# A change to a kernel

A Trainium2 kernel in Tile. Each change is traced through the code before it is run; then its result is given, and at the end why.

## The inputs

From the reference program:

~~~python
D_MODEL = 2048
BATCH = 1
SEQ = 256
DEPTH = 1
DEC_BATCH = 8
DEC_SEQ = 4
PAST_LEN = 2048
PAGE_SIZE = 128
MIX_WIDTH = D_MODEL
GLA_WIDTH = MIX_WIDTH // 2
HGRN_WIDTH = MIX_WIDTH - GLA_WIDTH
GLA_HEADS = 4
GLA_DK = GLA_WIDTH // 2 // GLA_HEADS
GLA_DV = GLA_WIDTH // GLA_HEADS
GLA_RANK = 16
GLA_TAU = 16.0
HGRN_EXPAND = 128
HGRN_HEADS = HGRN_WIDTH // HGRN_EXPAND
HGRN_DI = HGRN_WIDTH // HGRN_HEADS
D_FF = ((8 * D_MODEL // 3 + 255) // 256) * 256
CHUNK = 64
EPS = 1e-6
IN_SIZES = (GLA_HEADS * GLA_DK,
            GLA_HEADS * GLA_DK,
            GLA_WIDTH,
            GLA_RANK,
            GLA_WIDTH,
            HGRN_HEADS * HGRN_EXPAND,
            HGRN_HEADS * HGRN_EXPAND,
            HGRN_WIDTH,
            HGRN_WIDTH)
IN_WIDTH = sum(IN_SIZES)
kernel_name = "hymba_gla_hgrn2_macaron_step"
_drawn_inputs = setup_inputs
def setup_inputs(seed: int = 0) -> dict:
    key = jax.random.key(seed)
    ks = jax.random.split(key, 16)
    f32 = jnp.float32
    def nrm(k, shape, scale):
        return jax.random.normal(k, shape, f32) * scale
    return {
        "x_prompt": nrm(ks[0], (BATCH, SEQ, D_MODEL), 1.0),
        "x_sample": nrm(ks[1], (DEC_BATCH, DEC_SEQ, D_MODEL), 1.0),
        "state_gla": nrm(ks[2], (DEPTH, DEC_BATCH, GLA_HEADS, GLA_DK, GLA_DV), 1.0),
        "state_hgrn": nrm(ks[3], (DEPTH, DEC_BATCH, HGRN_HEADS, HGRN_EXPAND, HGRN_DI), 1.0),
        "norm_gains": 1.0 + nrm(ks[4], (DEPTH, 6, D_MODEL), 0.02),
        "ffn1_w_in": nrm(ks[5], (DEPTH, D_MODEL, 2 * D_FF), D_MODEL ** -0.5),
        "ffn1_w_out": nrm(ks[6], (DEPTH, D_FF, D_MODEL), D_FF ** -0.5),
        "ffn2_w_in": nrm(ks[7], (DEPTH, D_MODEL, 2 * D_FF), D_MODEL ** -0.5),
        "ffn2_w_out": nrm(ks[8], (DEPTH, D_FF, D_MODEL), D_FF ** -0.5),
        "mix_w_in": nrm(ks[9], (DEPTH, D_MODEL, IN_WIDTH), D_MODEL ** -0.5),
        "gla_w_gate_up": nrm(ks[10], (DEPTH, GLA_RANK, GLA_HEADS * GLA_DK), GLA_RANK ** -0.5),
        "gla_b_gate": nrm(ks[11], (DEPTH, GLA_HEADS * GLA_DK), 0.01),
        "gla_norm": 1.0 + nrm(ks[12], (DEPTH, GLA_DV), 0.02),
        "hgrn_gamma": nrm(ks[13], (DEPTH, HGRN_HEADS * HGRN_EXPAND), 0.1),
        "hgrn_norm": 1.0 + nrm(ks[14], (DEPTH, HGRN_DI), 0.02),
        "mix_w_out": nrm(ks[15], (DEPTH, MIX_WIDTH, D_MODEL), MIX_WIDTH ** -0.5),
    }
def setup_inputs(seed=0):
    import zlib
    import numpy as np
    out = dict(_drawn_inputs(seed))
    spreads = {}
    factors = {'gla_b_gate': 8.0, 'gla_norm': 5.893, 'hgrn_norm': 5.808}
    for name, (base, spread) in spreads.items():
        noise = np.random.default_rng([zlib.crc32(name.encode()), seed]).standard_normal(out[name].shape)
        drawn = base * np.exp(spread * noise) if base else spread * noise
        out[name] = __import__('jax').numpy.asarray(drawn.astype(out[name].dtype))
    for name, factor in factors.items():
        out[name] = (out[name] * factor).astype(out[name].dtype)
    return out
~~~

## The kernel

This version passes the check below. Parts that the changes do not touch are left out, as marked.

~~~python
import math
from contextlib import ExitStack
import concourse.bass as bass
import concourse.tile as tile
from concourse import mybir
from concourse.masks import make_identity
from concourse._compat import with_exitstack
F32 = mybir.dt.float32
F32R = mybir.dt.float32r
U8 = mybir.dt.uint8
AF = mybir.ActivationFunctionType
ALU = mybir.AluOpType
PSUM = bass.MemoryType.PSUM
P = 128
TP = 256
TS = 32
T = TP + TS
NB = 8
ST = 4
D = 2048
KT = D // P
DFF = 5632
CH = 512
NCH = DFF // CH
# ... lines 25 to 31 left out
class Weights:
    def __init__(self, tc, rawp, hlp):
# ... lines 34 to 37 left out
        self.behind = None
    def begin_extra(self, pool, units):
        self.extra, self.extra_units = pool, units
    def add(self, src):
        self.srcs.append(src)
# ... lines 43 to 66 left out
    def pieces(self, n):
        i = self.split
        raw = self.raws.pop(i)
# ... lines 70 to 83 left out
    def ahead(self, most=99):
        if self.behind is not None:
            ins, self.behind = self.behind, None
            with self.tc.issue_after(ins):
# ... lines 88 to 94 left out
    def next(self):
        if self.used >= self.split:
            self.ahead()
        p = self.parts.pop(self.used)
# ... lines 99 to 101 left out
def trunk_kernel(ctx, tc, x_prompt, x_sample, state_gla, state_hgrn, norm_gains, f1_in, f1_out, f2_in, f2_out,
                 mix_in, gla_up, gla_b, gla_norm, hgrn_gamma, hgrn_norm, mix_out, masks,
                 y_prompt, y_sample, sgp, shp, sgs, shs):
    nc = tc.nc
    V, S, G, PE = nc.vector, nc.scalar, nc.gpsimd, nc.tensor
    const = ctx.enter_context(tc.tile_pool(name="const", bufs=1))
    xpool = ctx.enter_context(tc.tile_pool(name="xpool", bufs=1))
    rawp = ctx.enter_context(tc.tile_pool(name="rawp", bufs=RAW_BUFS))
    hlp = ctx.enter_context(tc.tile_pool(name="hlp", bufs=HL_BUFS))
    mmp = ctx.enter_context(tc.tile_pool(name="mmp", bufs=5, space=PSUM))
    aux = ctx.enter_context(tc.tile_pool(name="aux", bufs=3, space=PSUM))
    sqp = ctx.enter_context(tc.tile_pool(name="sqp", bufs=2))
    colp = ctx.enter_context(tc.tile_pool(name="colp", bufs=2))
# ... lines 115 to 126 left out
    def act(out, in_, func, **kw):
        act_set(func)
        ins = S.activation(out, in_, func, **kw).ins
        order(ins, cur["load"])
        cur["users"].append(ins)
# ... lines 132 to 145 left out
    def ffn_ops():
        ops = [("in", 0, 1)]
        for c in range(1, NCH - 1):
            ops += [("in", c, 1), ("out", c - 1, 1)]
        return ops + [("in", NCH - 1, 1), ("out", NCH - 2, 2)]
    def ffn_units(w_in, w_out):
        for kind, c, n in ffn_ops():
            if kind == "in":
                block_units(w_in, c * CH, 0, KT)
                block_units(w_in, DFF + c * CH, 0, KT)
            else:
                for o in range(4):
                    block_units(w_out, o * 512, 4 * c, 4 * n)
    HORDER = [("hfq", 0), ("hi", 0), ("hfq", 1), ("hi", 1), ("hfq", 2), ("hfq", 3)]
    def wider(n):
        return {i for i in range(n - 44, n + 4) if i // 2 % 3 == (n + 2) // 2 % 3}
    ffn_units(f1_in[0], f1_out[0])
    mixer_start = len(W.srcs)
    mi = mix_in[0]
    for g in range(2):
        pair_units(mi, 256 * g, 512 + 256 * g, KT)
        block_units(mi, 1024 + 512 * g, 0, KT)
    for kind, g in HORDER:
        if kind == "hi":
            block_units(mi, 5136 + 512 * g, 0, KT)
        else:
            pair_units(mi, 4112 + 256 * g, 3088 + 256 * g, KT)
    for col in (2064, 2576, 6160, 6672):
        block_units(mi, col, 0, KT)
    for o in range(4):
        block_units(mix_out[0], o * 512, 0, KT)
    ffn2_start = len(W.srcs)
    ffn_units(f2_in[0], f2_out[0])
    ident = const.tile([P, P], F32, name="ident")
    make_identity(nc, ident)
    onesD = const.tile([P, P], F32, name="onesD")
    G.memset(onesD, 1.0 / D)
    epst = const.tile([P, 1], F32, name="epst")
    G.memset(epst, EPS)
    gate = const.tile([P, 3], F32, name="gate")
    prm = const.tile([P, 111], F32, name="prm")
    hg1 = const.tile([P, 2 * KT], F32, name="hg1")
# ... lines 188 to 193 stand in the diff
    x = [xpool.tile([P, T], F32, name=f"x{k}") for k in range(KT)]
    y = [xpool.tile([P, T], F32, name=f"y{k}") for k in range(KT)]
    xh = [xpool.tile([P, T], F32R, name=f"xh{k}") for k in range(KT)]
    xl = [xpool.tile([P, T], F32R, name=f"xl{k}") for k in range(KT)]
    rt = xpool.tile([P, T], F32, name="rt")
    rp = xpool.tile([P, T], F32, name="rp")
    acc = xpool.tile([P, T], F32, name="acc")
    def gain(i, k):
        return prm[:, i * KT + k:i * KT + k + 1]
    def split_to(parts, src, col):
        i1 = S.activation(parts[0], src, AF.Copy, scale=col).ins
        i2 = V.scalar_tensor_tensor(parts[1], src, col, parts[0].bitcast(F32), op0=ALU.mult, op1=ALU.subtract).ins
        return i1, i2
# ... lines 207 to 221 stand in the diff
        V.memset(xin[:, 2, :], 0.0)
        c = slice(j * TP, (j + 1) * TP)
        nc.sync.dma_start(xin[:, 0:2, :], x_prompt[0, :, c].rearrange("(t p) c -> p t c", p=P))
        nc.sync.dma_start(xin[0:TS, 2, :], x_sample[:, :, c].rearrange("b t c -> (b t) c"))
        xins.append(xin)
    load_x(0)
    W.load_row(0)
    W.load_row(1)
    load_x(1)
    W.load()
# ... lines 232 to 238 stand in the diff
            PE.matmul(ps[:, 0:P], onesD, onesD, start=True, stop=True)
    warm(7)
# ... lines 241 to 247 stand in the diff
            PE.transpose(tp[:, t * P:(t + 1) * P], xin[:, t, c], ident)
        PE.transpose(tp[:, TP:TP + P], xin[:, 2, c], ident)
        ins = split_to((xh[k], xl[k]), tp[:, 0:T], gain(0, k))
        with tc.issue_after(ins[0]), tc.issue_after(ins[1]):
            if k % 2:
# ... lines 253 to 258 stand in the diff
        with tc.issue_after(product[0]) if k >= FIRST else ExitStack():
            ins = x_tile(k)
        if k < 4:
            if k % 2 == 0:
                unit.append(W.pieces(2))
            with tc.issue_after(ins[0]), tc.issue_after(ins[1]):
                ins = next(unit[-1])
        if k % 2 == 1:
            if k >= 3:
# ... lines 268 to 275 stand in the diff
    warm(3)
    with tc.issue_after(ins[1]):
        V.tensor_scalar(hg1[:, 0:KT], prm[:, 16:32], 0.5, None, op0=ALU.mult)
        V.tensor_scalar(hg1[:, KT:], prm[:, 80:96], 0.5, None, op0=ALU.mult)
    def prm2():
        tp = auxtile("tp_prm2")
        PE.transpose(tp[:, 0:P], stage2, ident)
        V.tensor_copy(prm[:, 96:111], tp[:, 0:15])
    def lower_bounds():
        gam = prm[:, 100:108]
        V.tensor_tensor(lb, gam, gam, op=ALU.max)
        V.tensor_tensor(lb, gam, lb, op=ALU.subtract)
        act(lb, lb, AF.Exp)
        V.reciprocal(omlb, lb)
        V.tensor_tensor(omlb, lb, omlb, op=ALU.mult)
        V.tensor_tensor(lb, omlb, omlb, op=ALU.subtract)
        V.tensor_scalar(omlb, lb, -1.0, 1.0, op0=ALU.mult, op1=ALU.add)
    def sq_add(src, k, pool=0, late=KT, n=KT):
        sq = acc if k == 0 else sqp.tile([P, T], F32, name="sq", tag="sq")
        if k < late:
            ins = S.activation(sq, src, AF.Square).ins
        else:
            ins = V.tensor_tensor(sq, src, src, op=ALU.mult).ins
        if 0 < k < n:
            (G if k < pool else V).tensor_tensor(acc, acc, sq, op=ALU.add)
        return sq, ins
    def mean_cols(ms, parts, c0, c1, start):
        for i, part in enumerate(parts):
            for t, toks in enumerate(part):
                ins = PE.matmul(ms[:, c0 + t:c0 + t + 1], toks, onesD[:, 0:1], start=start and i + t == 0,
                                stop=i == len(parts) - 1, skip_group_check=True).ins
        rc = colp.tile([P, c1 - c0], F32, name="rc", tag="rc")
        act(rc, ms[:, c0:c1], AF.Sqrt, bias=epst)
        V.reciprocal(rc, rc)
        return rc, ins
    def spread(rc, name):
        ps = auxtile(name)
        for t in range(3):
            eye = ident if t < 2 else ident[:, P - TS:P]
            ins = PE.matmul(ps[:, t * P:min(t * P + P, T)], rc[:, t:t + 1].broadcast_to([P, P]), eye, start=t == 0,
                            stop=True, skip_group_check=True).ins
        return ps, ins
    def rstd(dst, part, name, tmps=None):
# ... lines 319 to 326 left out
        S.activation(t, r, AF.Square, scale=0.5 ** 0.5)
        S.activation(n, r, AF.Copy, scale=-1.0)
        V.scalar_tensor_tensor(t, ms[:, 0:T], EPS, t, op0=ALU.add, op1=ALU.mult)
        return V.scalar_tensor_tensor(dst, t, -1.5, n, op0=ALU.add, op1=ALU.mult).ins
    class PreNorm:
        def __init__(self, name, update, ahead, at):
            self.name, self.update, self.ahead, self.at, self.late = name, update, ahead, at, []
            self.tmps = None
        def tick0(self, k):
            for j in range(k + self.ahead, min(KT, k + self.ahead + 1)):
                self.split = self.update(j)
        def tick1(self, k):
            if k < 8:
                with tc.issue_after(self.split[0]), tc.issue_after(self.split[1]):
                    for j in (2 * k, 2 * k + 1):
                        sq_add(x[j], j)
            if k == self.at:
                ins = rstd(rt, acc, self.name, self.tmps and self.tmps())
                behind = [G.memset(gate[:, 0:1], 0.0).ins, V.tensor_copy(gate[:, 1:2], epst).ins,
                          S.activation(gate[:, 2:3], epst, AF.Copy).ins]
                self.behind = behind
                with ExitStack() as es:
                    for i in behind:
                        order(i, ins)
                        es.enter_context(tc.issue_after(i))
                    for f in self.late:
                        f()
    class Fill:
# ... lines 355 to 366 left out
        def products(self, mm, ps):
            self.ps = auxtile(self.name)
            n = 0
            for dst, parts in ((ps, self.tiles[0]), (self.ps[:, 0:T], self.tiles[1])):
                for k in range(EARLY):
                    for ready in mm(dst, k, parts[k], dst is not ps and k == EARLY - 1):
                        with ExitStack() as es:
                            if n >= self.some:
                                es.enter_context(tc.issue_after(self.mean if n < self.some + 5 else self.row))
# ... lines 376 to 379 left out
        def scaled(self):
            self.sum = sqp.tile([P, T], F32, name="fsum", tag="pn")
# ... lines 382 to 386 left out
    def post_norm(gcol, gnext, lasts, name, fill):
        parts = [[sq[:, c:c + P] for c in (0, P, T - P)] for sq in (acc, *(sq for sq, _ in lasts))]
        rc, fill.mean = mean_cols(auxtile(name), parts, 0, 3, True)
        if name != "postm":
            with tc.issue_after(lasts[-1][1]):
                W.ahead(1)
        def update(k):
            V.tensor_tensor(y[k], y[k], fill.scale[:, 0:T], op=ALU.mult)
            ins = V.scalar_tensor_tensor(x[k], y[k], gcol(k), x[k], op0=ALU.mult, op1=ALU.add).ins
            return *split_x(gnext, k), ins
        def go():
            fill.scale, fill.row = spread(rc, name + "s")
            for k in range(UPDATED):
                with ExitStack() as es:
                    if k == 1:
                        es.enter_context(tc.issue_after(ins[2]))
                    ins = update(k)
                if k == AHEAD:
                    W.behind = ins[0]
# ... lines 406 to 408 left out
    def block(name, nk, rhs, evac, width=512, tick=None, tail=1, hold=False, most=99, fill=None):
# ... lines 410 to 424 left out
        for u in range(nu - tail):
            w = ws.pop(0) if ws else W.next()
            for k in range(u * per, (u + 1) * per):
                if fill and k < UPDATED:
# ... lines 429 to 433 left out
                    with tc.issue_after(product[0]):
# ... lines 435 to 439 left out
                if tick is not None:
                    tick(k)
# ... lines 442 to 444 left out
        ws = [W.next() for _ in range(tail)]
        for f in range(nf):
            for k in range((nu - tail) * per, nk):
                mm(ws[k // per - (nu - tail)], f, k)
            evac(f, fill.total(ps[f][:, 0:T]) if fill and f == 0 else ps[f][:, 0:T])
        for k in range((nu - tail) * per, nk):
            if tick is not None:
                tick(k)
        if not hold:
            W.ahead()
    def xrhs(k):
        return xh[k], xl[k]
    def ffn(tag, gcol, gnext, pn, before, fill=None):
        final = gnext is None
        border = []
        with ExitStack() as pools:
            fp = pools.enter_context(tc.tile_pool(name=f"ffn{tag}", bufs=2))
            hid, final_tiles = {}, []
            def do_in(c):
                hh = fp.tile([P, 4, T], F32R, name=f"hh{tag}_{c}", tag="hh")
                hl = fp.tile([P, 4, T], F32R, name=f"hl{tag}_{c}", tag="hl")
                hid[c] = (hh, hl)
                gs = []
                def gate(g):
                    def run():
                        V.tensor_tensor(g, g, rt, op=ALU.mult)
                        act(g, g, AF.Silu)
                    return run
                def ev_gate(f, ps):
                    g = fp.tile([P, T], F32, name="g", tag="g", bufs=6)
                    gs.append(g)
                    if c == 0:
                        S.activation(g, ps, AF.Copy)
                        pn.late.append(gate(g))
                    else:
                        V.tensor_tensor(g, ps, rt, op=ALU.mult)
                        act(g, g, AF.Silu)
                def ev_up(f, ps):
                    u = fp.tile([P, T], F32, name="u", tag="u", bufs=3)
                    V.tensor_tensor(u, ps, rt, op=ALU.mult)
                    V.tensor_tensor(u, u, gs[f], op=ALU.mult)
                    S.activation(hh[:, f, :], u, AF.Copy)
                    V.tensor_tensor(hl[:, f, :], u, hh[:, f, :].bitcast(F32), op=ALU.subtract)
                if c == 0:
                    block(f"gate{tag}_0", KT, xrhs, ev_gate, tick=pn.tick0, most=1 if final else 0, fill=fill)
                    before.close()
                    if not final:
                        border.append(Border(mixer_start, hg1, gnext, 3))
                else:
                    block(f"gate{tag}_{c}", KT, xrhs, ev_gate)
# ... lines 495 to 501 stand in the diff
                    final_tiles.append((zp.tile([P, KT, 2, P], F32, name=f"{n}T"), zp.tile([P, D // 4], F32, name=f"{n}S")))
                final_tiles.append((zp.tile([P, 4, 8, TS], F32, name="b32"), zp.tile([P, 4, TS], F32, name="bs32")))
            def turn32(src, f):
                V.transpose(final_tiles[2][0][:, :, 2 * f:2 * f + 2, :],
                            src[:, 0:TP].rearrange("p (t q c) -> p q t c", t=2, q=4))
                V.transpose(final_tiles[2][1][:, f, :], src[:, TP:T])
            def move32(g, dst, dsts, queues):
                b32, bs32 = final_tiles[2]
                n = 0
                for b in range(4):
                    rows, cols = slice(b * TS, (b + 1) * TS), slice(b * TS, (b + 1) * TS)
                    for q in range(4):
                        queues[n % len(queues)].dma_start(
                            dst[q * TS:(q + 1) * TS, 4 * g:4 * g + 4, :, cols].rearrange("p k t c -> p (k t) c"),
                            b32[rows, q])
                        n += 1
                    queues[n % len(queues)].dma_start(
                        dsts[g * TS:(g + 1) * TS, :].rearrange("p (k c) -> p k c", c=P)[:, :, cols], bs32[rows])
            def by_token(src, k, dst, dsts):
                tp = auxtile("tp_f")
                for t in range(2):
                    PE.transpose(tp[:, t * P:(t + 1) * P], src[:, t * P:(t + 1) * P], ident)
                S.activation(dst[:, k], tp[:, 0:TP].rearrange("p (t c) -> p t c", c=P), AF.Copy)
            def samples(zss, dsts):
                tp = auxtile("tp_s")
                for f, z in enumerate(zss):
                    PE.transpose(tp[0:TS, f * P:(f + 1) * P], z[:, TP:T], ident)
                S.activation(dsts[3 * TS:P, :], tp[0:TS, :], AF.Copy)
            def do_out(c, n):
                hs = [hid.pop(c + i) for i in range(n)]
                if final:
                    zt, xt = final_tiles[0:2]
                end = c + n == NCH
                if end:
                    act_set(AF.Sqrt)
                    if not final:
                        border[0].fill.old()
                for o in range(4):
                    def ev(f, ps):
                        k = 4 * o + f
                        if c == 0:
                            S.activation(y[k], ps, AF.Copy)
                        else:
                            V.tensor_tensor(y[k], ps, y[k], op=ALU.add)
                        if end:
                            sq = sq_add(y[k], k, 0, KT - 2, KT - 1)
                            if k >= KT - 1:
                                lasts.append(sq)
                            if not final:
                                border[0].fill.new(k)
# ... lines 552 to 567 stand in the diff
                        if o == 3:
                            move32(c - 4, *xt, (G,))
            for kind, c, n in ffn_ops():
                do_out(c, n) if kind == "out" else do_in(c)
            if final:
                zt, xt = final_tiles[0:2]
                def rest():
                    by_token(zs[2], KT - 2, *zt)
                    by_token(zs[3], KT - 1, *zt)
                    samples(zs, zt[1])
                finish(lasts[0][0], rest, zt, xt)
                return None
        return post_norm(gcol, gnext, lasts, f"post{tag}", border[0].fill), border[0]
    def finish(last, rest, zt, xt):
        (zT, zS), (xT, xS) = zt, xt
        ms = auxtile("postf")
        rc, _ = mean_cols(ms, [[sq[:, t * P:(t + 1) * P] for t in range(2)] for sq in (acc, last)], 0, 2, True)
        four = []
        for sq in (acc, last):
            r = sqp.tile([P, 4, TS], F32, name="sq4", tag="pn")
            G.tensor_copy(r, sq[:, TP:T].unsqueeze(1).broadcast_to([P, 4, TS]))
            four.append([r.rearrange("p a b -> p (a b)")])
        rest()
        rcs, _ = mean_cols(ms, four, 2, 3, False)
        def add(o, z, x, t):
            V.scalar_tensor_tensor(o, z, rc[:, t:t + 1] if t < 2 else rcs, x, op0=ALU.mult, op1=ALU.add)
        for s in range(4):
            if s == 3:
                add(zS, zS, xS, 2)
                for q in range(4):
                    nc.sync.dma_start(y_sample[:, :, q * 512:(q + 1) * 512].rearrange("b t c -> (b t) c"),
                                      zS[q * TS:(q + 1) * TS, :])
            o = (hlp if s else rawp).tile([P, 2, 512], F32, name=f"o{s}", tag="wh" if s else "raw")
            for t in range(2):
                k = slice(4 * s, 4 * s + 4)
                add(o[:, t].rearrange("p (k c) -> p k c", c=P), zT[:, k, t], xT[:, k, t], t)
                nc.sync.dma_start(y_prompt[0, t * P:(t + 1) * P, s * 512:(s + 1) * 512], o[:, t])
    def mixer(pn, border):
        with ExitStack() as mx:
            gp = mx.enter_context(tc.tile_pool(name="gp", bufs=2))
            cst = mx.enter_context(tc.tile_pool(name="cst", bufs=1))
            tmp = mx.enter_context(tc.tile_pool(name="tmp", bufs=2))
            pn.tmps = lambda: [tmp.tile([P, T], F32, name=f"rs{t}", tag=t) for t in ("z", "lsg", "ls")]
            sp = []
            def scan_pool():
                border.pools.close()
                sp.append(mx.enter_context(tc.tile_pool(name="scan", bufs=2, side="right", reuse_waits="tile")))
                its.append(sp[0].tile([P, 256], F32, name="it", bufs=1))
                for i in range(2):
                    vs32.append(sp[0].tile([P, 512], F32, name=f"vs{i}", bufs=1))
                    qm.append(sp[0].tile([P, 9 * 64], F32R, name=f"qm{i}", bufs=1))
            ones = {dv: cst.tile([P, P], F32R, name=f"ones{dv}") for dv in (256, 128)}
            mk = cst.tile([P, 576], U8, name="mk")
            bmask = cst.tile([96, NB], F32, name="bmask")
            hgain = cst.tile([P, 3], F32, name="hgain")
            sel = cst.tile([P, TS], F32, name="sel")
            its, vs32, qm = [], [], []
            aw32, alr32 = y[KT - 2:], y[KT - 3]
            ahl = gp.tile([P, 1024], F32R, name="ahl", tag="V")
            aw = ahl[0:96, 512:1024]
            alr = cst.tile([96, T], F32R, name="alr")
            Dg = cst.tile([P, 2, 2, P], F32, name="Dg")
# ... lines 630 to 636 stand in the diff
                with tc.issue_after(pn.split[0]), tc.issue_after(pn.split[1]):
                    S.activation(av[:, :, 0:16], araw, AF.Copy)
                    V.tensor_tensor(av[:, :, 16:32], araw, av[:, :, 0:16].bitcast(F32), op=ALU.subtract)
            def setup():
                mi32 = sp[0].tile([P, 576], mybir.dt.int32, name="mi32", tag="Q", bufs=1)
                bm32 = tmp.tile([96, NB], mybir.dt.int32, name="bm32", tag="qs")
                G.dma_start(mi32, masks[:, 0:576])
                G.dma_start(bm32, masks[0:96, 576:584])
                for t in (*its, *vs32):
                    G.memset(t, 0.0)
                for g in range(2):
                    for i in range(6):
                        G.dma_start(aw32[g][16 * i:16 * i + 16, 0:256], gla_up[0][:, 256 * g:256 * g + 256])
                G.memset(Dg, 0.0)
                G.memset(Ds, 0.0)
                V.tensor_tensor(mi32[:, 0:64], mi32[:, 0:64],
                                mi32[:, 448:576].rearrange("p (n two) -> p n two", two=2)[:, :, 1], op=ALU.max)
                far = mi32[:, 384:448]
                some = tmp.tile([P, 1], mybir.dt.int32, name="some", tag="v3", bufs=4)
                V.tensor_reduce(some, mi32[:, 128:192], axis=mybir.AxisListType.X, op=ALU.max)
                G.tensor_tensor(far, mi32[:, 192:256], some.broadcast_to([P, 64]), op=ALU.mult)
                G.tensor_tensor(mi32[:, 192:256], mi32[:, 192:256], far, op=ALU.subtract)
                G.tensor_copy(mk, mi32)
                for a in range(2):
                    G.memset(qm[a].bitcast(F32), 0.0)
                V.tensor_tensor(sel, ident[:, 0:TS], ident[:, TS:2 * TS], op=ALU.add)
                G.tensor_copy(bmask, bm32)
                V.tensor_scalar(hgain, prm[:, 108:111], -0.5, None, op0=ALU.mult)
                for dv in (256, 128):
                    S.activation(ones[dv], onesD, AF.Copy, scale=float(D // dv))
            pn.late.append(setup)
            def halves(t, h, right):
                v = t[:, :, 0:T if h <= 2 else TP].rearrange("p a (n two k) -> p a n two k", two=2, k=h)
                return v[:, :, :, 1 if right else 0, :]
            def group_tiles(nm):
                return {n: gp.tile([P, 2, T], F32, name=f"{n}_{nm}", tag=n) for n in ("q", "k", "f")}
            def by_token(tp, src, src3):
                for t in range(2):
                    PE.transpose(tp[:, t * P:(t + 1) * P], src[:, t * P:(t + 1) * P], ident)
                PE.transpose(tp[0:96, TP:TP + P], src3, ident)
            def stack(dst, tp, low):
                S.activation(dst, tp[0:96, TP:TP + P], AF.Copy)
                r = slice(low, low + TS)
                V.tensor_tensor(dst[r, :], tp[r, TP:TP + P], dst[r, :].bitcast(F32), op=ALU.subtract)
            def vtiles(nm):
                vs32.append(vs32.pop(0))
                return (gp.tile([P, 2, 512], F32, name=f"V{nm}", tag="V"), vs32[-1],
                        gp.tile([96, 512], F32R, name=f"Vs{nm}", tag="Vs"))
            turns = []
            def ev_v(Vt, V32, Vs, y0=8):
                def ev(f, ps):
                    vt = y[y0 + f]
                    v3 = tmp.tile([P, 3, TS], F32, name="v3", tag="v3", bufs=4)
                    V.tensor_tensor(vt[:, 0:TP], ps[:, 0:TP], rt[:, 0:TP], op=ALU.mult)
                    V.tensor_tensor(v3, ps[:, TP:T].unsqueeze(1).broadcast_to([P, 3, TS]),
                                    rt[:, TP:T].unsqueeze(1).broadcast_to([P, 3, TS]), op=ALU.mult)
                    def turn():
# ... lines 694 to 696 left out
                        S.activation(Vt[:, 0:2, c], tp[:, 0:TP].rearrange("p (t c) -> p t c", c=P), AF.Copy)
                        S.activation(V32[0:TS, c], tp[0:TS, TP:TP + P], AF.Copy)
                        stack(Vs[:, c], tp, TS)
                    turns.append(turn)
# ... lines 701 to 707 left out
            def scan(d, Vt, V32, Vs, gla, ytile0, s0, sp_out, ss_out):
# ... lines 709 to 712 left out
                Q = sp[0].tile([P, 2, T], F32, name="Q", tag="Q", bufs=1)
                fs, c = [d["f"]], 0
                F = sp[0].tile([P, 2, 278], F32, name="F", tag="F", bufs=1)
                for n in (144, 72, 32, 16, 8, 4, 2):
                    fs.append(F[:, :, c:c + n])
# ... lines 718 to 721 left out
                def load_state():
                    if loads:
                        a, b0 = loads.pop(0)
                        t = sp[0].tile([P, nb, dv], F32, name="s0", tag="s0", bufs=5)
                        nc.sync.dma_start(t, s0[b0:b0 + nb, a].rearrange("b p v -> p b v"))
                        states[a, b0] = t
                R = sp[0].tile([P, 2, 2, T // 2], F32, name="R", tag="R", bufs=1)
# ... lines 729 to 735 left out
                def score01():
# ... lines 737 to 744 left out
                    for a in range(2):
                        c = T + a * TS
                        PE.matmul(po[0:TS, c:c + TS], k[:, a, TP:T], R[:, a, :, P:P + TS // 2],
# ... lines 748 to 771 left out
                def update(lv, keys=None):
                    h = 1 << lv
                    n = (T if h <= 2 else TP) // (2 * h)
                    f = fs[lv][:, :, 0:2 * n].rearrange("p a (n two) -> p a n two", two=2)
                    left, right = f[:, :, :, 0:1], f[:, :, :, 1:2]
# ... lines 777 to 779 left out
                    if keys is not False:
                        v = halves(k, h, False)
                        V.tensor_tensor(v, v, right.broadcast_to(v.shape), op=ALU.mult)
                    if h < P and not keys:
                        V.tensor_tensor(fs[lv + 1].unsqueeze(3), left, right, op=ALU.mult)
                def lay23(part):
                    if part == 0:
                        R2.append(sp[0].tile([P, 3, 2, TP // 2], F32, name="R2", tag="R", bufs=1))
# ... lines 788 to 791 left out
                    f = fs[2][:, :, 0:TP // 4].rearrange("p a (n four) -> p a n four", four=4)[:, :, :, 1:2]
# ... lines 793 to 810 left out
                def score(lv):
# ... lines 812 to 814 left out
                    if h == P:
                        for a in range(2):
                            PE.matmul(ps[:, a * P:(a + 1) * P], k[:, a, 0:P], Q[:, a, P:TP],
# ... lines 818 to 852 left out
                for step in range(LEVELS + 1):
# ... lines 854 to 860 left out
                    elif step == 1:
                        update(0)
                        lay(1, Q)
                    elif step == 2:
# ... lines 865 to 867 left out
                    elif step == 3:
                        put01(*pss.pop(1))
                        update(2, False)
                        lay23(1)
                    else:
# ... lines 873 to 875 left out
                        elif step == 5:
                            put23(*pss.pop(3))
                        else:
                            put(step - 2, pss.pop(step - 2))
                        update(step - 1)
                    if step == 3:
                        for a in range(2):
                            mh, ml = (qm[a][:, TS * i:TS * i + 544].rearrange("p (b c) -> p b c", c=68)[:, :, 0:ST]
                                      for i in range(2))
                            qa = Q[:, a, TP:T].rearrange("p (b t) -> p b t", t=ST)
                            S.activation(mh, qa, AF.Copy)
                            V.tensor_tensor(ml, qa, mh.bitcast(F32), op=ALU.subtract)
                            S.activation(K3[:, a], k[:, a, TP:T].unsqueeze(1).broadcast_to([P, 3, TS]), AF.Copy)
# ... lines 889 to 891 left out
                put(LEVELS - 1, pss.pop(LEVELS - 1))
# ... lines 893 to 897 left out
                def key_e(a, tp):
                    kd = sp[0].tile([P, 2, P], F32, name="kd", tag="kd")
                    ks = sp[0].tile([96, P], F32R, name="ks", tag="ks")
                    S.activation(kd, tp[:, 0:TP].rearrange("p (t c) -> p t c", c=P), AF.Copy)
# ... lines 902 to 909 left out
                def out(a):
                    vc = Vt[:, :, a * dv:(a + 1) * dv]
                    po, ss = auxtile("o"), auxtile("os")
                    for j in range(nv):
                        vj = vc[:, :, j * P:(j + 1) * P]
                        c0, c1, c2 = j * TP, j * TP + P, (j + 1) * TP
# ... lines 916 to 918 left out
                        c0 = TP + j * TS
# ... lines 920 to 922 left out
                def final(a):
# ... lines 924 to 927 left out
                    st = tmp.tile([P, dv], F32, name="st", tag="st", bufs=1)
                    S.activation(st, ps[:, 0:dv], AF.Copy)
                    G.dma_start(sp_out[a], st)
                def halve(a, b0):
                    load_state()
                    s = states[a, b0]
                    for i in range(2):
                        hl = sp[0].tile([P, 512], F32R, name="hl", tag="hl", bufs=4)
                        v = hl.rearrange("p (b two c) -> p b two c", two=2, c=dv)
                        sv = s[:, i * nb // 2:(i + 1) * nb // 2, :]
                        with tc.issue_after(pn.behind[1]), tc.issue_after(pn.behind[2]):
                            S.activation(v[:, :, 0, :], sv, AF.Copy)
                            V.tensor_tensor(v[:, :, 1, :], sv, v[:, :, 0, :].bitcast(F32), op=ALU.subtract)
                        hls.setdefault((a, b0), []).append(hl)
                def sample(a, b0):
                    s = states.pop((a, b0))
                    ks, bd = kds[a][1], bds.pop((a, b0))
# ... lines 945 to 951 left out
                    hl = hls.pop((a, b0))
                    for i in range(nb):
                        w = qm[a][:, (b0 + i) * 64:(b0 + i + 1) * 64]
                        for n in range(nv * i, nv * (i + 1)):
                            PE.matmul(pos[a][1][0:2 * TS, 0:TP], w, hl[n // 2][:, n % 2 * TP:(n % 2 + 1) * TP],
# ... lines 957 to 961 left out
                    G.dma_start(ss_out[b0:b0 + nb, a].rearrange("b p v -> p b v"), s)
# ... lines 963 to 968 left out
                def inter_b(a):
                    for j in range(nv):
                        c0 = TP + j * TS
                        PE.matmul(pos[a][1][:, c0:c0 + TS], its[0][:, j * P:(j + 1) * P], sel, start=False, stop=True,
                                  skip_group_check=True)
                def norm_a(a):
                    for j in range(nv):
                        yt = y[ytile0 + a * nv + j]
                        S.activation(yt[:, 0:TP], pos[a][0][:, j * TP:(j + 1) * TP], AF.Copy)
                        S.activation(yt[:, TP:T], pos[a][1][:, TP + j * TS:TP + (j + 1) * TS], AF.Copy)
# ... lines 979 to 983 left out
                    h = sqp.tile([P, T], F32R, name="nh", tag="pn")
                    l = sqp.tile([P, T], F32R, name="nl", tag="pn")
# ... lines 986 to 1011 left out
                for a in range(2):
# ... lines 1013 to 1031 left out
                    later.append([lambda: None, lambda: None, lambda a=a: norm_b(a), lambda a=a: norm_c(a)])
# ... lines 1033 to 1037 left out
            def tick(k=None):
                due = list(later)
                if turns and k != 0:
                    turns.pop(0)()
                step(k)
                for f in due:
                    f.pop(0)()
                    if not f:
                        later.remove(f)
            def step(k):
                if k is not None and gens and gens[0][2] and k < SCAN_LAG:
                    return
                while gens:
# ... lines 1051 to 1053 left out
                    except StopIteration:
                        gens.pop(0)
            def written(i):
                while gens and gens[0][0] <= i or later and i == 9:
                    tick()
            def ev_gla(d, first):
                def ev(f, ps):
                    dst = d["q"][:, f, :] if f < 2 else d["k"][:, f - 2, :]
                    scale = QSCALE if f < 2 else 1.0
                    if first:
                        S.activation(dst, ps, AF.Copy)
                        pn.late.append(lambda: V.scalar_tensor_tensor(dst, dst, scale, rt, op0=ALU.mult, op1=ALU.mult))
# ... lines 1066 to 1107 left out
            for g in range(2):
                d = group_tiles(f"g{g}")
                block(f"qk{g}", KT, xrhs, ev_gla(d, g == 0), tick=tick if g else pn.tick0, most=99 if g else 1,
# ... lines 1111 to 1113 left out
                if g == 0:
                    vt = vtiles("g0")
                    block("v0", KT, xrhs, ev_v(*vt),
                          tick=lambda k: (pn.tick1(k), split_lr() if k == 8 else a_lr() if k == 13 else None))
                    lower_bounds()
                    gla_decay(d, g)
                else:
                    gla_decay(d, g)
                    vt = vtiles("g1")
                    block("v1", KT, xrhs, ev_v(*vt), tick=tick)
                gens.append((g, scan(d, *vt, True, 4 * g, state_gla[0][:, 2 * g:2 * g + 2],
                                     sgp[0, 0, 2 * g:2 * g + 2], sgs[0][:, 2 * g:2 * g + 2]), True))
            ds, vts = {}, {}
            for kind, g in HORDER:
                if kind == "hi":
                    written(g)
                    vts[g] = vtiles(f"h{g}")
                    block(f"hi{g}", KT, xrhs, ev_v(*vts[g], 8 + 4 * g), tick=tick)
                else:
                    written(g)
                    ds[g] = group_tiles(f"h{g}")
                    block(f"hfq{g}", KT, xrhs, ev_hgrn(ds[g], g), tick=tick)
                for j in list(ds):
                    if j // 2 in vts:
                        c = slice((j % 2) * 256, (j % 2 + 1) * 256)
                        vt, v32, vs = vts[j // 2]
                        gens.append((2 + j, scan(ds.pop(j), vt[:, :, c], v32[:, c], vs[:, c], False, 8 + 2 * j,
# ... lines 1141 to 1151 left out
                        V.tensor_tensor(y[t], y[t], z, op=ALU.mult)
                    else:
                        s = z
                        act(z, z, AF.Silu)
                    V.tensor_tensor(y[t], y[t], s, op=ALU.mult)
                return ev
            def split_y(t):
                S.activation(xh[t], y[t], AF.Copy)
                V.tensor_tensor(xl[t], y[t], xh[t].bitcast(F32), op=ALU.subtract)
            def tick_silu(k):
                if k == 13:
                    written(9)
                    act_set(AF.Silu)
                else:
                    tick(k)
            def tick_last(k):
                if k < 12:
                    split_y(k)
            for n in range(4):
                block(f"gate{n}", KT, xrhs, ev_gate(n), tick=(tick, tick, tick_silu, tick_last)[n])
            for t in range(12, KT):
                split_y(t)
            act_set(AF.Sqrt)
        lasts = []
        border = Border(ffn2_start, prm[:, 3 * KT:], 4, 1)
        border.fill.old()
        for o in range(4):
            def ev(f, ps):
                k = 4 * o + f
                if k >= KT - 1:
                    lasts.append(sq_add(ps, k, 0, KT, KT - 1))
                ins = S.activation(y[k], ps, AF.Copy).ins
                if k < KT - 1:
                    _, i2 = sq_add(y[k], k, 0, KT - 2, KT - 1)
                if k == KT - 2:
                    with tc.issue_after(ins), tc.issue_after(i2):
                        W.ahead(1)
                border.fill.new(k)
            block(f"mo{o}", KT, xrhs, ev, tail=2 if o == 3 else 1, hold=o == 3)
        return post_norm(lambda k: gain(3, k), 4, lasts, "postm", border.fill), border
    class Border:
        def __init__(self, n, gains, gnext, some):
            self.pools = ExitStack()
# ... lines 1195 to 1201 stand in the diff
    ffn(2, lambda k: hg1[:, KT + k:KT + k + 1], None, PreNorm("pre3", u, UPDATED, 11), border.pools, border.fill)
_INS = ["x_prompt", "x_sample", "state_gla", "state_hgrn", "norm_gains", "ffn1_w_in", "ffn1_w_out", "ffn2_w_in",
        "ffn2_w_out", "mix_w_in", "gla_w_gate_up", "gla_b_gate", "gla_norm", "hgrn_gamma", "hgrn_norm", "mix_w_out"]
_OUTS = [(1, 256, 2048), (8, 4, 2048), (1, 1, 4, 128, 256), (1, 1, 8, 128, 128), (1, 8, 4, 128, 256),
         (1, 8, 8, 128, 128)]
def _masks():
    import numpy as np
    m = np.zeros((128, 584), np.int32)
    s = np.arange(128)[:, None]
    for lv in range(7):
        t = np.array([t for t in range(128) if (t >> lv) & 1])[None, :]
        m[:, lv * 64:(lv + 1) * 64] = (s >> lv) == (t >> lv) - 1
    m[:, 448:576] = np.eye(128)
    m[0:96, 576:] = (s[0:96] % 32 >> 2) == np.arange(8)[None, :]
    return m
def kernel(**inputs):
    import numpy as _np
    import concourse.bacc as _bacc
    import concourse.tile as _tile
    from concourse import mybir as _mybir
    from concourse.bass_utils import run_bass_kernel_spmd as _run
    nc = _bacc.Bacc("TRN2", target_bir_lowering=False, num_devices=1)
    arrays, args = {}, []
    for name in _INS + ["masks"]:
        a = _masks() if name == "masks" else _np.ascontiguousarray(inputs[name])
        arrays[f"in_{name}_dram"] = a
        args.append(nc.dram_tensor(f"in_{name}_dram", a.shape, _mybir.dt.from_np(a.dtype), kind="ExternalInput").ap())
    for i, shape in enumerate(_OUTS):
        args.append(nc.dram_tensor(f"out_{i}_dram", shape, _mybir.dt.float32, kind="ExternalOutput").ap())
    with _tile.TileContext(nc) as tc:
        trunk_kernel(tc, *args)
    r = _run(nc, [arrays], core_ids=[0])
    return tuple(r.results[0][f"out_{i}_dram"] for i in range(len(_OUTS)))
~~~

## The check

Each version is built for the chip and then run in the instruction-level simulator with its race detector on. The run must end, and the outputs must be finite and agree with the reference within bounds. A version can fail by a data race, a semaphore race, a deadlock, NaN or inf, wrong values, a read of memory that it has not written, or a refusal by the build. The simulator fills memory that was never written with NaN and refuses most reads of bytes that still belong to an earlier tile. Tile gives a tile its slot at its first write; tiles of one tag take their slots in the order in which the code first writes them, while other ready work may be reordered; a deadlock over slots is found when the kernel is built.

## Change 1, to the kernel above

~~~diff
--- before.py
+++ after.py
@@ -188,6 +188,7 @@
     lb = const.tile([P, 8], F32, name="lb")
     omlb = const.tile([P, 8], F32, name="omlb")
     FIRST = 2
+    TURNED = 8
     AHEAD = 4
     UPDATED = 8
     EARLY = 4
@@ -207,15 +208,11 @@
     def split_x(gi, k):
         return split_to((xh[k], xl[k]), x[k], gain(gi, k))
     first = ExitStack()
-    ldp = first.enter_context(tc.tile_pool(name="ld", bufs=8, side="right"))
+    ldp = first.enter_context(tc.tile_pool(name="ld", bufs=4, side="right"))
     stage = ldp.tile([96, P], F32, name="stage", bufs=1)
     stage2 = ldp.tile([P, P], F32, name="stage2", bufs=1)
     G.memset(stage2, 0.0)
     S.dma_start(stage, norm_gains.rearrange("o g (k p) -> (o g k) p", p=P))
-    G.dma_start(stage2[0:4, :], gla_b.rearrange("o (k p) -> (o k) p", p=P))
-    G.dma_start(stage2[4:12, :], hgrn_gamma.rearrange("o (k p) -> (o k) p", p=P))
-    G.dma_start(stage2[12:14, :], gla_norm.rearrange("o (k p) -> (o k) p", p=P))
-    G.dma_start(stage2[14:15, :], hgrn_norm)
     xins = []
     def load_x(j):
         xin = ldp.tile([P, 3, TP], F32, name=f"xin{j}", tag="xin")
@@ -232,7 +229,19 @@
     load_x(2)
     W.load()
     load_x(3)
-    load_x(4)
+    xb = ldp.tile([P, KT - TURNED, T // TS, TS], F32, name="xb", bufs=1)
+    for b in range(4):
+        G.dma_start(xb[b * TS:(b + 1) * TS, :, TP // TS, :],
+                    x_sample.rearrange("b t (k q c) -> (b t) k q c", q=4, c=TS)[:, TURNED:KT, b, :])
+    for k in range(TURNED, KT):
+        for b in range(4):
+            c = k * P + b * TS
+            G.dma_start(xb[b * TS:(b + 1) * TS, k - TURNED, 0:TP // TS, :],
+                        x_prompt[0, :, c:c + TS].rearrange("(n p) c -> p n c", p=TS))
+    G.dma_start(stage2[0:4, :], gla_b.rearrange("o (k p) -> (o k) p", p=P))
+    G.dma_start(stage2[4:12, :], hgrn_gamma.rearrange("o (k p) -> (o k) p", p=P))
+    G.dma_start(stage2[12:14, :], gla_norm.rearrange("o (k p) -> (o k) p", p=P))
+    G.dma_start(stage2[14:15, :], hgrn_norm)
     def warm(n):
         ps = auxtile("warm")
         for _ in range(n):
@@ -241,7 +250,15 @@
     tp = auxtile("tp_prm")
     PE.transpose(tp[:, 0:96], stage, ident[0:96, 0:96])
     V.tensor_copy(prm[:, 0:96], tp[:, 0:96])
+    def x_turn(k, ins):
+        if TURNED <= k < KT:
+            with tc.issue_after(ins[1]):
+                V.transpose(x[k], xb[:, k - TURNED].rearrange("p n c -> p (n c)"))
     def x_tile(k):
+        if k >= TURNED:
+            ins = split_x(0, k)
+            x_turn(k + 1, ins)
+            return ins
         xin, c = xins[k // 2], slice(k % 2 * P, (k % 2 + 1) * P)
         tp = auxtile(f"tp_x{k}")
         for t in range(2):
@@ -253,6 +270,7 @@
                 S.activation(x[k], tp[:, 0:T], AF.Copy)
             else:
                 V.tensor_copy(x[k], tp[:, 0:T])
+        x_turn(k + 1, ins)
         return ins
     unit = []
     def x_first(k):
@@ -268,8 +286,6 @@
                 with tc.issue_after(ins[0]), tc.issue_after(ins[1]):
                     W.ahead(1)
             W.fill()
-            if k // 2 + 5 < KT // 2:
-                load_x(k // 2 + 5)
         return ins
     for k in range(FIRST):
         ins = x_first(k)
@@ -495,7 +511,7 @@
                 if final and c == 0:
                     last_pool()
                 block(f"up{tag}_{c}", KT, xrhs, ev_up, tick=pn.tick1 if c == 0 else None)
-            lasts, zs = [], []
+            lasts, zs, waiting = [], [], []
             def last_pool():
                 zp = pools.enter_context(tc.tile_pool(name="last", bufs=1, side="right", reuse_waits="tile"))
                 for n in ("z", "x"):
@@ -552,16 +568,21 @@
                             else:
                                 z = fp.tile([P, T], F32, name="z", tag="z", bufs=4)
                                 S.activation(z, y[k], AF.Copy, scale=gcol(k))
-                                if o < 3:
+                                if o < 2:
                                     turn32(z, f)
                                     if f == 3:
                                         move32(o, *zt, (G, nc.sync))
+                                elif o == 2:
+                                    waiting.append(lambda: turn32(z, f))
+                                    if f == 3:
+                                        waiting.append(lambda: move32(o, *zt, (G, nc.sync)))
                                 else:
                                     if f > 1:
                                         by_token(zs[f - 2], k - 2, *zt)
                                     zs.append(z)
                     block(f"out{tag}_{c}_{o}", 4 * n, lambda k: [t[:, k % 4, :] for t in hs[k // 4]], ev,
-                          tail=2 if end and o == 3 else 1, hold=end and o == 3)
+                          tail=2 if end and o == 3 else 1, hold=end and o == 3,
+                          tick=lambda k: waiting.pop(0)() if waiting and k else None)
                     k = 4 * (c - 4) + o
                     if final and 0 <= k < KT:
                         turn32(x[k], o)
@@ -630,7 +651,8 @@
             Ds = cst.tile([P, 2, TS], F32, name="Ds")
             Dflat = Dg.rearrange("p i a c -> p (i a) c")
             araw = tmp.tile([P, KT, 16], F32, name="araw", tag="ls")
-            S.dma_start(araw, mi[:, 2048:2064].rearrange("(k p) c -> p k c", p=P))
+            with tc.issue_after(pre1.behind[2]):
+                S.dma_start(araw, mi[:, 2048:2064].rearrange("(k p) c -> p k c", p=P))
             G.memset(ahl[:, 512:].bitcast(F32), 0.0)
             def split_lr():
                 av = ahl[:, 0:32 * KT].rearrange("p (k c) -> p k c", c=32)
@@ -1195,7 +1217,7 @@
             W.begin_extra(self.pools.enter_context(tc.tile_pool(name=f"hx{gnext}", bufs=2, side="right")), wider(n))
             self.fill = Fill(self.pools.enter_context(tc.tile_pool(name=f"fl{gnext}", bufs=1, side="right")),
                              f"fill{gnext}", gains, gnext, some)
-    pn = PreNorm("pre1", x_first, FIRST, 11)
+    pn = pre1 = PreNorm("pre1", x_first, FIRST, 11)
     pn.late.append(prm2)
     u, border = ffn(1, lambda k: hg1[:, k:k + 1], 2, pn, first)
     u, border = mixer(PreNorm("pre2", u, UPDATED, 10), border)
~~~

### Trace

1. Hunks in diff order.
   - `TURNED = 8` is a new constant.
   - Pool `ld` drops from 8 to 4 `xin` slots, and the four `stage2` loads leave this place.
   - `load_x(4)` goes. A new tile `xb` [128, 8, 9, 32] is filled by 4 + 32 DMAs from `G`, and the `stage2` loads follow.
   - `x_turn` writes `x[k]` by `V.transpose` from `xb`, and `x_tile` takes a short path for k ≥ 8.
   - `x_turn(k + 1, ins)` is also called at the end of the long path.
   - The later `load_x` calls go from `x_first`.
   - A list `waiting` is created per `ffn`.
   - For `o == 2` the final `turn32` and `move32` calls are put in `waiting`, and the out blocks get a `tick` that pops one entry.
   - The `araw` DMA is put behind `pre1.behind[2]`.
   - `pre1` names the first PreNorm.

2. Space in `ld`. One `xin` is 3·256·4 = 3072 B. Eight took 24576 B. Four take 12288 B and `xb` takes 8·9·32·4 = 9216 B, 21504 B in all. The pool shrinks.

3. Are all `xin` tiles still loaded? `load_x(0)` to `load_x(3)` run, in that order, giving `xins[0..3]`, which serve k = 0..7 through `xins[k // 2]`. For k ≥ 8 `x_tile` returns before it indexes `xins`. Four tiles take four slots, so none is reused. Closed.

4. Shapes of the `xb` loads. Sample: the view (b t) k q c has sizes 32, 16, 4, 32. `[:, 8:16, b, :]` is [32, 8, 32], and `xb[32b:32b+32, :, 8, :]` is [32, 8, 32]. Prompt: columns c..c+32 as p n c are [32, 8, 32], and the destination `xb[..., k - 8, 0:8, :]` is [32, 8, 32]. Slots 0..7 and 8 of each tile cover all nine on all four partition groups, so each of 8 × 9 × 4 blocks is written once. Dim 0 alone carries the partitions, as the Trainium skill's SBUF page asks.

5. Does the transpose give the right layout? The VectorE page says that DVE transposes 32×32 blocks independently. Input block (b, n) holds in row p, column c the value x[32n + p, 128k + 32b + c]. Transposed in place, row 32b + c and column 32n + p hold feature 32b + c of token 32n + p. That is feature-major `x[k]`, with samples in columns 256..287. [128, 288] is 4 × 9 blocks, SBUF to SBUF. Correct.

6. Who writes `x[k]` before `split_x(0, k)` for k ≥ 8? `x_tile(7)` ends in `x_turn(8, ins)`, `x_tile(8)` calls `x_turn(9, ins)`, and so on up to `x_turn(15)` from `x_tile(14)`. `x_turn(16)` fails `k < KT`. Calls to `x_tile` go in k order, two in the `FIRST` loop and then through `tick0` with `ahead` = 2. Each write precedes its read in trace order, and Tile orders them. Closed.

7. `stage2`: `G.memset` comes first, then the DMAs to rows 0:4, 4:12, 12:14 and 14:15. `prm2`, which reads it, is a late call from `tick1`, traced after them. Rows and values are unchanged. Closed.

8. `pre1.behind[2]` in `mixer`: `behind` is set in `tick1` at k = 11 of ffn 1's `up` block, and `mixer` is called after `ffn(1, ...)` returns. `pre1` is bound before that call. `behind[2]` is an `S.activation` and the new follower is an `S.dma_start`, the same engine in the same trace order, so no cycle arises. Closed.

9. The deferred calls. In the last out operation c = 9 and n = 2, so `end` holds and a block has `4 * n` = 8 K-tiles. Do the lambdas keep the right names? `lambda: turn32(z, f)` closes over `z` and `f`, both locals of one call of `ev`, so each entry has its own. `lambda: move32(o, *zt, (G, nc.sync))` closes over `o`, and `o` is the loop variable of `do_out` (`for o in range(4):`). Python reads it when the lambda runs, not when it is appended. `zt` is not changed in that loop. The question becomes: is `o` still 2 at the pop?

10. Count of pops within block `o == 2`. `ev` runs only from `evac(f, ...)`, after the leading units, so before it `waiting` is empty and ticks do nothing. The four `evac` calls append turn 0, turn 1, turn 2, turn 3, move: five entries. After `evac` the ticks run `for k in range((nu - tail) * per, nk)`, with tail 1, that is the last `per` values of k.

11. How large is `per`? The line that sets it is left out, but block `o == 3` of the same shape uses `tail=2`, takes `W.next()` twice, and indexes `ws[k // per - (nu - tail)]`. Eight K-tiles therefore have at least two units, so `per` ≤ 4. The tile `o0`, [P, 2, 512] on tag "raw", points to 2. With `per` = 4 the ticks k = 4..7 pop four turns and leave the move. With `per` = 2 the ticks k = 6, 7 pop turns 0 and 1. In both cases the move stays behind.

12. The move is thus popped in the block made when `o == 3`: for `per` = 2 at k = 1, 2, 3 (turn 2, turn 3, move, the `k` test skipping 0), for `per` = 4 after its `evac`. `o` is then 3, so `move32(3, zT, zS)` runs. It writes `dst[..., 12:16, ...]` and `dsts[96:128]` with the data of features 8..11.

13. Does anything else write zT[:, 8:12] or zS[64:96]? `move32(0)` and `move32(1)` give 0:8 and rows 0:64. `by_token` gives k = 12..15 and `samples` gives rows `3 * TS:P`. The x side moves go to `xt`. No writer is left for zT[:, 8:12] and zS[64:96].

14. Who reads them? `finish`: at s = 2, `add(o[:, t]..., zT[:, 8:12, t], xT..., t)`, and at s = 3 `add(zS, zS, xS, 2)` over all partitions. These bytes were never written under that tile. `last` is a bufs=1 pool on the right side, opened after `before.close()` freed the right-side border pools there, so the bytes either belong to earlier tiles or are NaN.

15. Could wrong values be met first? zT[:, 12:14] may also be overwritten by the misplaced move, but nothing reads it for output before s = 3, after the s = 2 read. Slot reuse of `z` (4 slots) is ordered: turns 2 and 3 read their tiles, and a new `z` waits for the old tile's release. For `per` = 4 no turn is left over.

16. Weighing. The input path, the `stage2` move and the `araw` ordering hold. The late binding of `o` in the deferred `move32` happens on every schedule and leaves a quarter of the final z tile unwritten, and `finish` reads it. The forecast is a read of memory that this tile never had written, refused at the s = 2 `add` or just after it.

Verdict before the run: it reads memory that it has not written, or goes out of bounds (chance of passing: 3 in 100).

### Result

The version read memory that it had not written, or went out of bounds.

~~~text
RuntimeError: Attempt to read data for sbuf tensor zT_16795 (id: 1981) accessed memory that's potentially conflicting with
  - fill4xl0_15370 (line 375, id: 1823)
  - fill4xh1_15371 (line 375, id: 1824)
  - fill4xl1_15372 (line 375, id: 1825)
  - fill4xh2_15373
~~~

## Trying a fix

Steps 9 and 12 to 14 found it: the deferred `move32` reads `o` as 3. The message's read of `zT_16795` (id 1981) meets bytes of `fill4xl0_15370` (id 1823) and further fill tiles; its list is cut at `fill4xh2_15373`. The repair must keep 2 from the append.

~~~diff
--- before.py
+++ after.py
@@ -576,5 +576,5 @@
                                     waiting.append(lambda: turn32(z, f))
                                     if f == 3:
-                                        waiting.append(lambda: move32(o, *zt, (G, nc.sync)))
+                                        waiting.append(lambda o=o: move32(o, *zt, (G, nc.sync)))
                                 else:
                                     if f > 1:
~~~

`o=o` is evaluated inside `ev` while block 2 runs, so `move32` fills zT[:, 8:12] and zS[64:96]. For `per` of 1, 2 or 4 all five entries are popped before `finish`, and the four turns precede the next `z` write. No other `turn32` touches `b32` in between, since c = 9 gives k from 20. Sizes and counts stay. What remains is a second fault hidden in the input path or in queue order, which seems unlikely. Chance of passing: 88 in 100.

The patched version passed the check.

The run confirms that binding `o` at the append is enough for this check; it was not run on a chip. The patch cures the fault and gives up nothing: the turns and the move of group 2 stay deferred, with no added order. That all five entries are popped before `finish` rests on a left-out line for `per`, of which the forecast tries 1, 2 and 4. No hunk was tested alone.

## Why change 1 failed

The deciding rule is that a closure reads its variable when it is called. It comes from the code's language; the refusal comes from the message. Before the change `move32` was called at once, inside `ev`, while `o` still named the group.

A chip would be harmed, by the code: group 2 of the outputs would be computed from stale SBUF bytes (not run).

The trace in hindsight. Steps 9 and 12 to 14 decided it, and they hold. Recounted: five entries; xin 3072 B each; `xb` 9216 B. Step 11 rests on a left-out line for `per`; both values it tries, 2 and 4, leave the move for the next block, so the verdict does not depend on which holds. Step 15's possible overwrite of 12:14 shares the same cause and goes with the repair. The result settles step 14's open choice: the bytes still belonged to earlier tiles. The patched version keeps the input path, the `stage2` move and the `araw` ordering, so the check accepts these together.

To carry over. When a call inside a loop is deferred into a list of lambdas, check each captured name for whether it is rebound before the lambda runs: `z` and `f` belonged to one call of `ev`, `o` to the surrounding loop. Then list which slices of the destination lose their writer.
